# A change to a kernel

A Trainium2 kernel in raw Bass. Each change is traced through the code before it is run; then its result is given, and at the end why.

## The inputs

From the reference program:

~~~python
D_MODEL = 1024
BATCH = 1
SEQ = 1024
DEPTH = 1
D_MIX = D_MODEL
ATTN_WIDTH = D_MIX // 2
CONV_WIDTH = D_MIX - ATTN_WIDTH
DV = 128
N_ATTN_HEADS = ATTN_WIDTH // DV
DK = DV // 2
ROT_DIM = DK // 4
ROPE_THETA = 500000.0
Q_COLS = N_ATTN_HEADS * 2 * DK
K_COLS = N_ATTN_HEADS * 2 * DK
V_COLS = N_ATTN_HEADS * DV
IN_COLS = Q_COLS + K_COLS + V_COLS + 3 * CONV_WIDTH
CONV_K = 3
Q_BLOCK = 128
NORM_EPS = 1e-6
N_GROUPS = 4
EXPERTS_PER_GROUP = 8
N_EXPERTS = N_GROUPS * EXPERTS_PER_GROUP
TOP_K = 2
D_FF_EXPERT = D_MODEL // 2
MOE_BLOCK = 256
kernel_name = "hymba_diffattn_shortconv_hiermoe"
_drawn_inputs = setup_inputs
def setup_inputs(seed: int = 0) -> dict:
    key = jax.random.key(seed)
    ks = jax.random.split(key, 24)
    f32 = jnp.float32
    def nrm(k, shape, scale):
        return jax.random.normal(k, shape, f32) * scale
    def gain(k, shape):
        return 1.0 + 0.02 * jax.random.normal(k, shape, f32)
    x = jax.random.normal(ks[0], (BATCH, SEQ, D_MODEL), f32)
    offsets = jax.random.randint(ks[1], (BATCH, 1), 0, 1024, dtype=jnp.int32)
    positions = (offsets + jnp.arange(SEQ, dtype=jnp.int32)[None, :]).astype(jnp.int32)
    return {
        "x": x,
        "positions": positions,
        "attn_norm_gain": gain(ks[2], (DEPTH, D_MODEL)),
        "w_in": nrm(ks[3], (DEPTH, D_MODEL, IN_COLS), D_MODEL ** -0.5),
        "q_norm_gain": gain(ks[4], (DEPTH, DK)),
        "k_norm_gain": gain(ks[5], (DEPTH, DK)),
        "lambda_q1": nrm(ks[6], (DEPTH, DK), 0.1),
        "lambda_k1": nrm(ks[7], (DEPTH, DK), 0.1),
        "lambda_q2": nrm(ks[8], (DEPTH, DK), 0.1),
        "lambda_k2": nrm(ks[9], (DEPTH, DK), 0.1),
        "subln_gain": gain(ks[10], (DEPTH, DV)),
        "conv_w": nrm(ks[11], (DEPTH, CONV_K, CONV_WIDTH), CONV_K ** -0.5),
        "conv_out_gain": gain(ks[12], (DEPTH, CONV_WIDTH)),
        "w_out": nrm(ks[13], (DEPTH, D_MIX, D_MODEL), D_MIX ** -0.5),
        "ffn_norm_gain": gain(ks[14], (DEPTH, D_MODEL)),
        "w_group_router": nrm(ks[15], (DEPTH, D_MODEL, N_GROUPS), D_MODEL ** -0.5),
        "w_expert_router": nrm(ks[16], (DEPTH, N_GROUPS, D_MODEL, EXPERTS_PER_GROUP), D_MODEL ** -0.5),
        "w_gate": nrm(ks[17], (DEPTH, N_EXPERTS, D_MODEL, D_FF_EXPERT), D_MODEL ** -0.5),
        "w_up": nrm(ks[18], (DEPTH, N_EXPERTS, D_MODEL, D_FF_EXPERT), D_MODEL ** -0.5),
        "w_down": nrm(ks[19], (DEPTH, N_EXPERTS, D_FF_EXPERT, D_MODEL), D_FF_EXPERT ** -0.5),
    }
def setup_inputs(seed=0):
    import zlib
    import numpy as np
    out = dict(_drawn_inputs(seed))
    spreads = {}
    factors = {'q_norm_gain': 3.172,
     'k_norm_gain': 3.496,
     'lambda_q1': 2.882,
     'lambda_k2': 6.07,
     'subln_gain': 11.991,
     'conv_out_gain': 10.747,
     'ffn_norm_gain': 6.108}
    for name, (base, spread) in spreads.items():
        noise = np.random.default_rng([zlib.crc32(name.encode()), seed]).standard_normal(out[name].shape)
        drawn = base * np.exp(spread * noise) if base else spread * noise
        out[name] = __import__('jax').numpy.asarray(drawn.astype(out[name].dtype))
    for name, factor in factors.items():
        out[name] = (out[name] * factor).astype(out[name].dtype)
    return out
~~~

## The kernel

This version passes the check below. Parts that the changes do not touch are left out, as marked.

~~~python
from contextlib import ExitStack
import concourse.bass as bass
from concourse import mybir
F32 = mybir.dt.float32
F32R = mybir.dt.float32r
BF16 = mybir.dt.bfloat16
U32 = mybir.dt.uint32
I32 = mybir.dt.int32
ALU = mybir.AluOpType
ACT = mybir.ActivationFunctionType
AX = mybir.AxisListType
P = 128
T = 1024
D = 1024
NT = T // P
KC = D // P
# ... lines 17 to 23 stand in the diff
FIRST = 5
EARLY = ((), (0,), (1,), (2,), (3, 4), (5,), (6,), ())
CONV = 512
# ... lines 27 to 59 left out
        self.eng, self.sem, self.n, self.start, self.i, self.steps = eng, sem, 0, 0, None, 0
# ... lines 61 to 75 left out
def layer_kernel(nc, x, positions, attn_norm_gain, w_in, q_norm_gain, k_norm_gain, lambda_q1,
# ... lines 77 to 79 left out
    with ctx:
# ... lines 81 to 84 left out
        def at(name, kb, shape, dtype=F32):
            return nc.alloc_sbuf_tensor_at(name, shape, dtype, offset=base + int(kb * KB))
        ps = ctx.enter_context(nc.psum_tensor("banks", [P, 8, 512], F32))
        def sem(name):
            return ctx.enter_context(nc.semaphore(name))
        xn2_rows = nc.dram_tensor("xn2_rows", [T, D], F32, kind="Internal").ap()
# ... lines 91 to 110 left out
        rstd_x = at("rstd_x", 4.0625, [P, NT])
# ... lines 112 to 120 left out
        xT_hi = [at(f"xT_hi{h}", 8 + 32 * h, [P, KC, T // 2], F32R) for h in range(2)]
        xT_lo = [at(f"xT_lo{h}", 24 + 32 * h, [P, KC, T // 2], F32R) for h in range(2)]
        kvq = at("kvq", 72, [P, NT, 2048])
        kvq_r = at("kvq_r", 72, [P, NT, 2048], F32R)
# ... lines 125 to 131 stand in the diff
        q_hi = at("q_hi", 164, [P, KC, 3 * P], F32R)
        c_raw = [at(f"c_raw{b}", 176 + 4 * b, [P, KC, P]) for b in range(2)]
        c_lo = [at(f"c_lo{b}", 176 + 4 * b, [P, KC, P], F32R) for b in range(2)]
        c_hi = [at(f"c_hi{b}", 184 + 4 * b, [P, KC, P], F32R) for b in range(2)]
# ... lines 136 to 144 left out
        wo_hi = [at(f"wo_hi{n}", 40 - 32 * n, [P, CT, D], F32R) for n in range(2)]
        wo_lo = [at(f"wo_lo{n}", 56 - 32 * n, [P, CT, D], F32R) for n in range(2)]
        wo_raw = [at(f"wo_raw{n}", 56 - 32 * n, [P, CT, D]) for n in range(2)]
# ... lines 148 to 157 left out
        h_sb = [at(f"h_sb{b}", 184 + 4 * b, [P, D]) for b in range(2)]
        hn = at("hn", 192, [P, KC, P])
        hnT = at("hnT", 196, [P, KC, P])
        gain2 = at("gain2", 200, [P, D])
        w_route = at("w_route", 204, [P, KC, GROUPS + E])
# ... lines 163 to 178 left out
        h_rstd = at("h_rstd", 206.875, [P, 2])
# ... lines 180 to 182 left out
        rows = [at(f"rows{b}", 160 + 4 * b, [SLOTS, KC, P]) for b in range(2)]
        rT_hi = [at(f"rT_hi{b}", 168 + 3 * b, [P, KC, SLOTS], F32R) for b in range(2)]
        rT_lo = [at(f"rT_lo{b}", 174 + 3 * b, [P, KC, SLOTS], F32R) for b in range(2)]
# ... lines 186 to 189 left out
        y_sb = [at(f"y_sb{b}", 192 + 4 * b, [SLOTS, D]) for b in range(2)]
        table_i = at("table_i", 200, [SLOTS, BLOCKS], U32)
        table_w = at("table_w", 200.25, [SLOTS, BLOCKS])
        spare_xT = at("spare_xT", 168, [P, KC, SLOTS])
# ... lines 194 to 218 left out
        gain2_c = place(at, kept, "gain2_c", [P, KC])
# ... lines 220 to 222 left out
        table_summed = sem("table_summed")
# ... lines 224 to 227 left out
        def load_part(eng, e, q, buffer, done):
            if q < 4:
                rows_of = (w_gate, w_up)[q % 2][0, bass.ds(e, 1)].rearrange("a (p c) n -> p (a c) n", c=KC)
# ... lines 231 to 243 left out
        s.x_rows, s.positions, s.attn_norm_gain, s.w_in = x_rows, positions, attn_norm_gain, w_in
# ... lines 245 to 247 left out
        s.w_group_router, s.w_expert_router, s.out_rows, s.xn2_rows = w_group_router, w_expert_router, out_rows, xn2_rows
        s.cos2, s.sin2, s.qk_gain, s.conv_taps, s.sub_gain = cos2, sin2, qk_gain, conv_taps, sub_gain
        s.neg_lam, s.neg_half, s.ones_col, s.eps_qk, s.eps_o = neg_lam, neg_half, ones_col, eps_qk, eps_o
# ... lines 251 to 257 stand in the diff
        s.wo_hi, s.wo_lo, s.wo_raw, s.probs, s.probs1, s.q_dup = wo_hi, wo_lo, wo_raw, probs, probs1, q_dup
        s.mapsT, s.qt_hi, s.qt_lo, s.ma_hi, s.ma_lo = mapsT, qt_hi, qt_lo, ma_hi, ma_lo
        s.mc_hi, s.mc_lo, s.h_sb, s.hn, s.hnT = mc_hi, mc_lo, h_sb, hn, hnT
        s.gain2, s.w_route, s.logits, s.o_sb, s.o_sq, s.inv_var = gain2, w_route, logits, o_sb, o_sq, inv_var
        s.qk_ss, s.qk_rstd, s.neg_max, s.sums, s.inv_sums = qk_ss, qk_rstd, neg_max, sums, inv_sums
        s.ratio, s.o_ss, s.o_rstd, s.h_ss, s.h_rstd = ratio, o_ss, o_rstd, h_ss, h_rstd
        s.load_tile, s.load_part = load_tile, load_part
        s.landed, s.used = landed, used
        s.at, s.in_slot, s.entry, s.places_a, s.chosen_a = at, in_slot, entry, places_a, chosen_a
# ... lines 267 to 272 left out
        s.loaded, s.table_parts, s.table_summed, s.table_i = loaded, table_parts, table_summed, table_i
# ... lines 274 to 278 left out
        s.rows_in = [sem(f"rows_in{b}") for b in range(2)]
        x = experts(nc, sem, s)
        front(nc, sem, s, x, spare_blocks(nc, sem, s, x))
def front(nc, sem, s, later, spare):
# ... lines 283 to 285 left out
    gain1_in = sem("gain1_in")
# ... lines 287 to 293 left out
    gain2_in = sem("gain2_in")
    route_in = sem("route_in")
    h_stored = [sem(f"h_stored{b}") for b in range(2)]
    hn_stored = sem("hn_stored")
# ... lines 298 to 300 left out
    xn_ready = sem("xn_ready")
# ... lines 302 to 309 left out
    q_hi_ready = sem("q_hi_ready")
    q_lo_ready = sem("q_lo_ready")
    c_hi_ready = sem("c_hi_ready")
    c_lo_ready = sem("c_lo_ready")
# ... lines 314 to 355 left out
    wo_lo_ready = sem("wo_lo_ready")
    half_done = sem("half_done")
# ... lines 358 to 363 stand in the diff
    routed = sem("routed")
    route_consts = sem("route_consts")
# ... lines 366 to 373 left out
    dve_own = sem("dve_own")
# ... lines 375 to 397 left out
    def tile_head(g):
        return TILES[g // HEADS], g % HEADS
# ... lines 400 to 413 left out
        return xT[t // 4][:, :, t % 4 * P:(t % 4 + 1) * P]
    def wo_at(w, k):
# ... lines 416 to 423 stand in the diff
        if g < 2:
            return 0, g
# ... lines 426 to 444 left out
    def h_bank(i, part):
        return 7 if i < NT - 2 else 2 * part
    def count_cols(i):
        return ps[:, 1, i * E:(i + 1) * E]
    CNT = slice(NT * E, (NT + 1) * E)
# ... lines 450 to 456 stand in the diff
            def load_x(t):
                sp.dma_start(s.x_stage[t][:], s.x_rows[t * P:(t + 1) * P, :]).then_inc(x_in[(t + 2) // 2 if t > 1 else t], 16)
            def load_q(h):
                for j, col in enumerate((COL_Q, COL_K, COL_V)):
                    sp.dma_start(s.q_raw[:, :, j, :], w_in_pc[:, :, h * P + col:h * P + col + P]).then_inc(qw_in, 16)
            def load_c(j):
                col = (COL_C, COL_U, COL_B)[j % 3] + j // 3 * P
                sp.dma_start(s.c_raw[j % 2][:], w_in_pc[:, :, col:col + P]).then_inc(cw_in[j % 2], 16)
            def load_h(i):
                t = TILES[i]
                sp.dma_start(s.h_sb[i % 2][:], s.x_rows[t * P:(t + 1) * P, :]).then_inc(h_in[i % 2], 16)
            def load_wo(n):
                sp.dma_start(s.wo_raw[n][:], s.w_out[0].rearrange("(k p) n -> p k n", p=P)[:, n * CT:(n + 1) * CT, :]).then_inc(wo_in[n], 16)
# ... lines 470 to 476 stand in the diff
                load_q(0)
                for m, g in enumerate((s.q_norm_gain, s.k_norm_gain)):
                    for n in range(2):
                        sp.dma_start(s.qk_gain[:, m, n, :], g[0:1, :].to_broadcast([P, DK])).then_inc(small_in, 16)
                for j, g in enumerate(s.lambdas):
                    sp.dma_start(s.lam4[:, j, :], g[0:1, :].to_broadcast([P, DK])).then_inc(small_in, 16)
# ... lines 483 to 508 left out
            sp.dma_start(s.gain2[:], s.ffn_norm_gain[0:1, :].to_broadcast([P, D])).then_inc(gain2_in, 16)
# ... lines 510 to 515 left out
            for i in range(NT):
                t, b = TILES[i], i % 2
# ... lines 518 to 521 left out
                if i == NT - 1:
                    sp.wait_ge(half_done, 4 * NT - 2)
                    for j in range(CONV_KEYS[0], CONV_KEYS[1]):
# ... lines 525 to 539 stand in the diff
            sp.wait_ge(hn_stored, 16 * NT)
            for b in range(2):
# ... lines 542 to 544 left out
        def _(pool):
            own = Order(pool, pool_own)
            def rstd_x(t):
                pool.wait_ge(x_squared, t + 1)
                own.then(pool.tensor_scalar(s.ss_x[:, t:t + 1], s.ss_x[:, t:t + 1], 1.0 / D, EPS, ALU.mult, ALU.add))
                pool.tensor_tensor(s.rstd_x[:, t:t + 1], s.ss_x[:, t:t + 1], s.neg_half[:, t:t + 1], ALU.pow).then_inc(x_rstd_ready, 1)
            def rotate(p):
# ... lines 552 to 557 left out
                own.mark(pool.tensor_tensor(s.rot_a[:], qk[:, :, 0:ROT],
                                            s.cos2[:, i:i + 1, :].to_broadcast([P, 4, ROT]), ALU.mult))
                own.mark(pool.tensor_tensor(s.rot_b[:, :, 0:half], qk[:, :, half:ROT],
                                            s.sin2[:, i:i + 1, 0:half].to_broadcast([P, 4, half]), ALU.mult))
                own.then(pool.tensor_tensor(s.rot_b[:, :, half:ROT], qk[:, :, 0:half],
                                            s.sin2[:, i:i + 1, half:ROT].to_broadcast([P, 4, half]), ALU.mult))
# ... lines 564 to 582 left out
            def double_q(g):
# ... lines 584 to 591 left out
                pool.tensor_copy(s.q_dup[g % 2][:], q_of(t, h).unsqueeze(2).to_broadcast([P, 2, 2, DK])).then_inc(q_doubled, 1)
            def rstd_o(g):
                c = slice(g % 2, g % 2 + 1)
# ... lines 595 to 598 left out
            def rstd_h(i):
                c = slice(i % 2, i % 2 + 1)
                pool.wait_ge(h_squared, i + 1)
                if i == NT - 1:
                    pool.wait_ge(h_squared, i + 2)
                    own.then(pool.tensor_tensor(s.h_ss[:, c], s.h_ss[:, c], s.h_ss[:, 1 - i % 2:2 - i % 2], ALU.add))
                own.then(pool.tensor_tensor(s.h_rstd[:, c], s.h_ss[:, c], s.eps_qk[:, 0:1], ALU.add))
                pool.tensor_tensor(s.h_rstd[:, c], s.h_rstd[:, c], s.neg_half[:, 0:1], ALU.pow).then_inc(h_rstd_ready, 1)
# ... lines 607 to 618 left out
            for t in range(4):
                rstd_x(t)
# ... lines 621 to 625 left out
            rstd_x(4)
            rstd_x(5)
            for p in range(PROJ):
                rotate(p)
                rstd_qk(p)
                if p < 2:
                    rstd_x(6 + p)
# ... lines 633 to 641 left out
            def route_constants():
                own.then(iota(s.iota_f[:], [[1, E]], 0))
                pool.tensor_scalar(s.iota_f[:], s.iota_f[:], 1.0 / 64, None, ALU.mult).then_inc(route_consts, 1)
                for i in range(NT):
                    iota(s.tok[:, i:i + 1], [[0, 1]], TILES[i] * P - NO_TOKEN, 1).then_inc(route_consts, 1)
                iota(s.iota_r[:], [[1, SLOTS]], 0).then_inc(route_consts, 1)
                pool.wait_ge(route_in, 16 * (2 + GROUPS))
                pool.tensor_tensor(s.w_route[:], s.w_route[:], s.gain2_c[:].unsqueeze(2).to_broadcast([P, KC, GROUPS + E]),
# ... lines 650 to 661 left out
                    route_constants()
            rstd_o(SLOTS_2 - 2)
# ... lines 664 to 669 stand in the diff
            for b in range(2):
                pool.wait_ge(h_stored[b], 16 * (NT // 2))
            for e in range(2):
                pool.indirect_dma_start(
                    out=s.rows[e][:].rearrange("p c q -> p (c q)"), out_offset=None, in_=s.xn2_rows,
                    in_offset=bass.IndirectOffsetOnAxis(ap=s.table_i[:, e:e + 1], axis=0),
                    bounds_check=last_row, oob_is_err=False).then_inc(s.rows_in[e], 16)
# ... lines 677 to 681 left out
        def _(act):
            def square_x(t):
# ... lines 684 to 686 left out
                act.activation(s.squares[:], s.x_stage[t][:], ACT.Square, accum_out=s.ss_x[:, t:t + 1]).then_inc(x_squared, 1)
            def round_x(t):
                act.wait_ge(xn_turned, t + 1)
                act.copy(tile_of(s.xT_hi, t).rearrange("p (a c) q -> p a c q", a=2),
                         quad(x_banks(t)[1])).then_inc(xhi_ready, 1)
            def round_q(h):
# ... lines 693 to 705 stand in the diff
                if p >= 1:
                    act.wait_ge(ss_ready, p)
                act.activation(s.qk_sq[:], ps[:, p % 2, 0:256].rearrange("p (g d) -> p g d", g=4), ACT.Square,
                               scale=DK ** -0.5).then_inc(qk_squared, 1)
                act.copy(v_of(t, h), ps[:, p % 2, 256:384]).then_inc(v_copied, 1)
            def round_k(p):
                h, t = head_tile(p)
                act.wait_ge(k_turned, p + 1)
                act.copy(k_of(t, h), ps[:, 6 + p % 2, 0:256].rearrange("p (m q) -> p m q", m=2)).then_inc(k_hi_ready, 1)
            def copy_c(n):
# ... lines 716 to 719 left out
                act.copy(s.c_sb[:], ps[:, 2 + n % 2, :]).then_inc(c_copied, 1)
            def round_qt(g):
                act.wait_ge(q_turned, g + 1)
                act.copy(s.qt_hi[g % 2][:], ps[:, 5, 256:512].rearrange("p (m q) -> p m q", m=2)).then_inc(qt_hi_ready, 1)
# ... lines 724 to 729 left out
            def copy_maps(g, part):
                n = min(tile_head(g)[0] + 1 - 4 * part, 4)
                if part == 0:
# ... lines 733 to 735 left out
                act.copy(s.mapsT[:, 4 * part:4 * part + n, :], ps[:, 4, 0:n * P].rearrange("p (k q) -> p k q", q=P)).then_inc(
                    mapsB_copied if part else mapsA_copied, 1)
            def square_o(g):
# ... lines 739 to 742 left out
                act.activation(s.o_sq[:], ps[:, 5, 0:DV], ACT.Square, scale=s.inv_sums[:, g % 4, 0:1],
                               accum_out=s.o_ss[:, g % 2:g % 2 + 1]).then_inc(o_squared, 1)
            def round_oT(g):
                i, h = g // HEADS, g % HEADS
                act.wait_ge(o_turned, g + 1)
                if i >= 2 and h == 0:
                    act.wait_ge(half_done, 4 * (i - 1))
                act.activation(s.ma_hi[i % 2][:, h, :], o_turned_at(g), ACT.Identity, scale=s.sub_gain[:]).then_inc(oT_hi_ready, 1)
            def round_mc(i):
                t = TILES[i]
                act.wait_ge(bz_ready, 2 * CT - 1 if i == 0 else 2 * CT)
                if i >= 1:
                    act.wait_ge(half_done, 4 * i - 2)
                act.copy(s.mc_hi[:], s.mixC[:, :, t * P:(t + 1) * P]).then_inc(mc_hi_ready, 1)
            def square_h(i):
                b = i % 2
                act.wait_ge(h_ready, 2 * i + 2)
                if i >= 1:
                    act.wait_ge(hn_stored, 16 * i)
                act.activation(s.hn[:].rearrange("p c q -> p (c q)"), s.h_sb[b][:], ACT.Square, scale=D ** -0.5,
                               accum_out=s.h_ss[:, b:b + 1]).then_inc(h_squared, 1)
            def square_last_h(n):
                i, b = NT - 1, (NT - 1) % 2
                act.wait_ge(h_ready, 2 * i + n + 1)
                act.wait_ge(hn_stored, 16 * i)
                if n:
                    act.wait_ge(h_rstd_ready, i)
# ... lines 770 to 775 stand in the diff
                    act.wait_ge(routed, i)
                act.copy(s.hnT[:, 4 * part:4 * part + 4, :], ps[:, h_bank(i, part), :].rearrange("p (c q) -> p c q", q=P)).then_inc(hnT_copied, 1)
            def copy_logits(i):
                act.wait_ge(routed, i + 1)
                act.wait_ge(h_rstd_ready, i + 1)
                if i >= 2:
                    act.wait_ge(chosen, i - 1)
                act.activation(s.logits[:, i % 2, :], ps[:, 4, 128:128 + GROUPS + E], ACT.Identity,
                               scale=s.h_rstd[:, i % 2:i % 2 + 1]).then_inc(logits_copied, 1)
# ... lines 785 to 790 left out
            def round_wo_conv(m):
                act.wait_ge(wo_in[1], 16)
                act.wait_ge(taps_in, 16 * (CT + 1))
                act.activation(s.wo_hi[1][:, m, :], s.wo_raw[1][:, m, :], ACT.Identity, scale=s.conv_taps[:, m, 3:4]).then_inc(wo_hi_ready, 1)
            def split_hi(i):
                act.wait_ge(s.loaded[i], s.landed(i))
                act.copy(s.w_hi[i][:], s.raw[i][:]).then_inc(s.hi_ready, 1)
# ... lines 798 to 840 left out
            for g in range(SLOTS_2):
# ... lines 842 to 864 left out
                for k in chunks_at(g):
                    act.wait_ge(wo_in[0], 16)
                    act.copy(wo_at(s.wo_hi, k), wo_at(s.wo_raw, k)).then_inc(wo_hi_ready, 1)
# ... lines 868 to 876 left out
            for part in range(2):
                copy_hnT(NT - 2, part)
            round_oT(SLOTS_2 - 1)
# ... lines 880 to 895 stand in the diff
            exponent_top(NT - 1)
            act.wait_ge(mc_ready, NT)
# ... lines 898 to 904 left out
        def _(dve):
            own = Order(dve, dve_own)
            do = own.then
            def normalise(t):
# ... lines 909 to 929 stand in the diff
                    dve.wait_ge(qk_done, 2 * p)
                dve.tensor_tensor(s.qk_scaled[:], ps[:, p % 2, 0:256].rearrange("p (g d) -> p g d", g=4),
# ... lines 932 to 935 left out
            def scale_qk(p):
# ... lines 937 to 942 left out
                dve.tensor_tensor(s.k_tm[p % 2][:], s.qk_scaled[:, 2:4, :].unsqueeze(2).to_broadcast([P, 2, 2, DK]),
                                  rstd(1).unsqueeze(2).unsqueeze(3).to_broadcast([P, 2, 2, DK]), ALU.mult).then_inc(qk_done, 1)
                dve.tensor_tensor(q_of(t, h), s.qk_scaled[:, 0:2, :], rstd(0).unsqueeze(2).to_broadcast([P, 2, DK]),
                                  ALU.mult).then_inc(qk_done, 1)
            def low_k(p):
                h, t = head_tile(p)
                dve.wait_ge(k_hi_ready, p + 1)
                dve.tensor_tensor(k_of(t, h)[DK:], ps[DK:, 6 + p % 2, 0:256].rearrange("p (m q) -> p m q", m=2),
                                  k_of(t, h)[DK:].bitcast(F32), ALU.subtract).then_inc(k_ready, 1)
# ... lines 952 to 974 left out
            def low_qt(g):
                dve.wait_ge(qt_hi_ready, g + 1)
                dve.tensor_tensor(s.qt_lo[g % 2][:], ps[:, 5, 256:512].rearrange("p (m q) -> p m q", m=2),
                                  s.qt_hi[g % 2][:].bitcast(F32), ALU.subtract).then_inc(qt_ready, 1)
# ... lines 979 to 997 left out
            def low_oT(g):
                i, h = g // HEADS, g % HEADS
                dve.wait_ge(oT_hi_ready, g + 1)
                dve.scalar_tensor_tensor(s.ma_lo[i % 2][:, h, :], o_turned_at(g), s.sub_gain[:], s.ma_hi[i % 2][:, h, :].bitcast(F32),
                                         ALU.mult, ALU.subtract).then_inc(oT_ready, 1)
            def add_x(i, n):
                b = i % 2
                h = s.h_sb[b][:, half_cols(n)]
                dve.wait_ge(h_in[b], 16 * (i // 2 + 1))
                dve.wait_ge(half_done, 4 * i + n + 3)
                if i == 0:
                    dve.wait_ge(conv_rstd, 1)
                dve.scalar_tensor_tensor(h, ps[:, 6 + n, :], s.rstd_c[:, TILES[i]:TILES[i] + 1], h, ALU.mult, ALU.add).then_inc(h_ready, 1)
            def normalise_h(i, parts=(0, 1)):
                b = i % 2
                rows = lambda a: a.rearrange("p (q c) -> p q c", c=KC)
                dve.wait_ge(h_rstd_ready, i + 1)
                dve.wait_ge(gain2_in, 16)
                for n in range(2):
                    q = slice(n * P // 2, (n + 1) * P // 2)
                    if n in parts:
                        dve.scalar_tensor_tensor(s.hn[:].rearrange("p c q -> p q c")[:, q, :], rows(s.h_sb[b][:])[:, q, :], s.h_rstd[:, b:b + 1],
                                                 rows(s.gain2[:])[:, q, :], ALU.mult, ALU.mult).then_inc(hn_ready, 1)
            def low_mc(i):
                t = TILES[i]
                dve.wait_ge(mc_hi_ready, i + 1)
                dve.tensor_tensor(s.mc_lo[:], s.mixC[:, :, t * P:(t + 1) * P], s.mc_hi[:].bitcast(F32), ALU.subtract).then_inc(mc_ready, 1)
# ... lines 1025 to 1107 left out
            def low_wo_conv(m):
                dve.wait_ge(wo_hi_ready, m + 1)
                dve.scalar_tensor_tensor(s.wo_lo[1][:, m, :], s.wo_raw[1][:, m, :], s.conv_taps[:, m, 3:4],
                                         s.wo_hi[1][:, m, :].bitcast(F32), ALU.mult, ALU.subtract).then_inc(wo_lo_ready, 1)
            def split_lo(i):
                dve.wait_ge(s.hi_ready, i + 1)
                dve.tensor_tensor(s.w_lo[i % RING][:], s.raw[i % RING][:], s.w_hi[i % HI][:].bitcast(F32),
                                  ALU.subtract).then_inc(s.lo_ready, 1)
# ... lines 1116 to 1138 left out
            dve.wait_ge(gain1_in, 16)
# ... lines 1140 to 1160 left out
            for p in range(PROJ):
# ... lines 1162 to 1171 left out
                if p == 2:
                    dve.wait_ge(lam_exp, 1)
                    do(dve.tensor_tensor(s.neg_lam[:], s.lamd[:, 3:4], s.lamd[:, 2:3], ALU.subtract))
# ... lines 1175 to 1196 left out
            for g in range(SLOTS_2):
# ... lines 1198 to 1212 left out
                if i is not None and q >= 2:
                    add_x(i, q - 2)
                for k in chunks_at(g):
                    dve.wait_ge(wo_hi_ready, CT + k + 1)
                    dve.tensor_tensor(wo_at(s.wo_lo, k), wo_at(s.wo_raw, k), wo_at(s.wo_hi, k).bitcast(F32),
                                      ALU.subtract).then_inc(wo_lo_ready, 1)
# ... lines 1219 to 1230 left out
            normalise_h(NT - 2)
            fill_entries(0, FIRST)
            weigh_tokens(FIRST)
# ... lines 1234 to 1249 stand in the diff
            weigh_tokens(NT - 1)
            fill_entries(NT - 1, NT)
            place_tile(NT - 1)
            finish_parts()
            dve.wait_ge(s.table_summed, 1)
            do(dve.tensor_scalar(s.table_i[:, 0:E], ps[0:SLOTS, 3, 0:E], float(NO_TOKEN), None, add))
            dve.sem_inc(table_ready, 1)
            do(dve.tensor_copy(s.table_w[:, 0:E], ps[0:SLOTS, 3, E:2 * E]))
            dve.wait_ge(counted, 5)
            do(dve.tensor_copy(s.cnt[:], ps[:, 1, CNT]))
# ... lines 1260 to 1265 left out
        def _(pe):
            def turn_x(t):
                a, _ = x_banks(t)
                pe.wait_ge(xn_ready, t + 1)
                if t >= 2:
                    pe.wait_ge(xlo_ready, t - 1 if t < 5 else t)
                for c in range(KC):
                    ins = pe.transpose(ps[:, a + c // 4, (c % 4) * P:(c % 4 + 1) * P], s.xn[t % 2][:, c * P:(c + 1) * P], ident[:])
                ins.then_inc(xn_turned, 1)
# ... lines 1275 to 1294 stand in the diff
                    m, kind, h2 = unit(n - 2)
# ... lines 1296 to 1301 stand in the diff
                if 1 in parts:
                    ins.then_inc(unit_done, 1)
# ... lines 1304 to 1354 left out
            def turn_maps(g, part):
                t = tile_head(g)[0]
                if part == 0:
# ... lines 1358 to 1369 left out
                for j in range(4 * part, min(t + 1, 4 * part + 4)):
                    ins = pe.transpose(ps[:, 4, (j % 4) * P:(j % 4 + 1) * P], s.probs[g % 2][:, j * P:(j + 1) * P], ident[:])
                ins.then_inc(mapsB_turned if part else mapsA_turned, 1)
            def turn_o(g):
# ... lines 1374 to 1378 left out
                if g == BEFORE_LAST:
                    pe.wait_ge(h_ready, 2 * NT - 2)
                    pe.wait_ge(hnT_copied, 2 * (NT - 2))
# ... lines 1382 to 1393 left out
            def multiply_out(i, q):
# ... lines 1395 to 1405 left out
                if q == 1 and i >= 1:
                    pe.wait_ge(h_ready, 2 * i)
                    if i < NT - 1:
                        pe.wait_ge(hnT_copied, 2 * i)
# ... lines 1410 to 1422 left out
                ins.then_inc(half_done, 1)
            def turn_h(i, part):
                if i < NT - 2:
                    pe.wait_ge(h_ready, 2 * i + 2)
                    if part:
                        pe.wait_ge(hnT_copied, 2 * i + 1)
                else:
                    pe.wait_ge(h_ready, 2 * i + part + 1)
                    pe.wait_ge(exp_done[part], SLOTS_2)
                    if i == NT - 1:
                        pe.wait_ge(hnT_copied, 2 * i)
# ... lines 1434 to 1452 stand in the diff
                    for b in range(i + 1):
                        ins = pe.matmul(count_cols(i), s.before_b[:] if b == i else s.ones_b[:], s.chosen_a[:, b, :],
# ... lines 1455 to 1497 left out
            for g in range(SLOTS_2):
# ... lines 1499 to 1521 left out
                if turn_b_at(g) is not None:
                    route_tile(turn_b_at(g), g)
# ... lines 1524 to 1532 left out
            count_tile(FIRST)
            route_tile(NT - 2, None)
# ... lines 1535 to 1543 stand in the diff
            sum_table(FIRST + 1, NT - 1)
            count_tile(NT - 1)
            pe.wait_ge(placed, 3)
# ... lines 1547 to 1550 left out
            for n in range(WARM):
# ... lines 1552 to 1554 left out
def place(at, rooms, name, shape, dtype=F32):
# ... lines 1556 to 1580 left out
    x.which = place(s.at, large, "which", [P, TOP_K * NT, E])
    x.beyond = place(s.at, large, "beyond", [P, TOP_K * NT, MORE])
    return x
def spare_count(dve, do, s, x):
    mul, add = ALU.mult, ALU.add
    row = lambda a, k, m: a.unsqueeze(1).to_broadcast([P, k, m])
    col = lambda a, k, m: a.unsqueeze(2).to_broadcast([P, k, m])
# ... lines 1588 to 1592 left out
def spare_places(dve, do, s, x):
    mul, add, sub = ALU.mult, ALU.add, ALU.subtract
    row = lambda a, k, m: a.unsqueeze(1).to_broadcast([P, k, m])
    col = lambda a, k, m: a.unsqueeze(2).to_broadcast([P, k, m])
# ... lines 1597 to 1600 left out
def spare_choices(dve, do, s, x):
    n = TOP_K * NT
    mul, add = ALU.mult, ALU.add
    flat = lambda a: a.rearrange("p k t -> p (k t)")
    row = lambda a, k, m: a.unsqueeze(1).to_broadcast([P, k, m])
    col = lambda a, k, m: a.unsqueeze(2).to_broadcast([P, k, m])
# ... lines 1607 to 1615 left out
def spare_parts(dve, do, s, x):
# ... lines 1617 to 1619 left out
    col = lambda a, k, m: a.unsqueeze(2).to_broadcast([P, k, m])
    do(dve.tensor_tensor(x.in_slot[:], col(flat(s.slot[:]), n, SLOTS), s.iota_r[:].unsqueeze(1).to_broadcast([P, n, SLOTS]), eq))
    do(dve.tensor_tensor(x.in_block[:], col(x.first[:], n, SPARE), s.iota_b[:].unsqueeze(1).to_broadcast([P, n, SPARE]), eq))
    for k in range(TOP_K):
        part = slice(k * NT, (k + 1) * NT)
# ... lines 1625 to 1630 left out
def experts(nc, sem, s):
    ps = s.ps
    rows_in = s.rows_in
# ... lines 1634 to 1664 left out
    def gpsimd(pool):
        last_row = pool.to_reg(T - 1)
        def gather(e):
            pool.wait_ge(rows_turned[1], e - 1)
            pool.indirect_dma_start(
                out=s.rows[e % 2][:].rearrange("p c q -> p (c q)"), out_offset=None, in_=s.xn2_rows,
                in_offset=bass.IndirectOffsetOnAxis(ap=s.table_i[:, e:e + 1], axis=0),
                bounds_check=last_row, oob_is_err=False).then_inc(rows_in[e % 2], 16)
# ... lines 1673 to 1687 left out
    def scalar(act):
        def split_hi(i):
            if i >= HI:
                act.wait_ge(s.loaded[i % RING], s.landed(i))
                act.wait_ge(s.used, i - HI + 1)
                act.copy(s.w_hi[i % HI][:], s.raw[i % RING][:]).then_inc(s.hi_ready, 1)
        def round_rows(e, n):
            act.wait_ge(rows_turned[n], e + 1)
            act.copy(s.rT_hi[e % 2][:, half(n), :], turned_rows(e, n)).then_inc(rT_hi_ready, 1)
# ... lines 1697 to 1699 left out
        def round_hid(e):
            act.wait_ge(hid_turned, e + 1)
            act.copy(s.hidT_hi[e % 2][:], turned_hid()).then_inc(hT_hi_ready, 1)
        def copy_y(e):
# ... lines 1704 to 1706 left out
            act.copy(s.y_sb[e % 2][:].rearrange("p (a n) -> p a n", a=2), ps[0:SLOTS, 2:4, :]).then_inc(y_ready, 1)
# ... lines 1708 to 1730 left out
        act.copy(s.y_sb[(E - 1) % 2][:, 0:512], ps[0:SLOTS, 2, :]).then_inc(y_ready, 1)
    def vector(dve):
        own = Order(dve, spare_steps)
        def split_lo(i):
            if i >= AHEAD:
                dve.wait_ge(s.hi_ready, i + 1)
                dve.tensor_tensor(s.w_lo[i % RING][:], s.raw[i % RING][:], s.w_hi[i % HI][:].bitcast(F32),
                                  ALU.subtract).then_inc(s.lo_ready, 1)
        def low_rows(e, n):
            dve.wait_ge(rT_hi_ready, 2 * e + n + 1)
            dve.tensor_tensor(s.rT_lo[e % 2][:, half(n), :], turned_rows(e, n), s.rT_hi[e % 2][:, half(n), :].bitcast(F32),
                              ALU.subtract).then_inc(rT_lo_ready, 1)
# ... lines 1743 to 1749 left out
        def low_hid(e):
            dve.wait_ge(hT_hi_ready, e + 1)
            dve.tensor_tensor(s.hidT_lo[e % 2][:], turned_hid(), s.hidT_hi[e % 2][:].bitcast(F32),
                              ALU.subtract).then_inc(hT_lo_ready, 1)
# ... lines 1754 to 1779 left out
    def tensor(pe):
        def turn_rows(e, n):
            if n == 0:
                pe.wait_ge(rows_in[e % 2], (e // 2 + 1) * 16)
# ... lines 1784 to 2000 left out
~~~

## The check

Each version is built for the chip and then run in the instruction-level simulator with its race detector on. The run must end, and the outputs must be finite and agree with the reference within bounds. A version can fail by a data race, a semaphore race, a deadlock, NaN or inf, wrong values, a read of memory that it has not written, or a refusal by the build. The simulator fills memory that was never written with NaN and refuses most reads of bytes that still belong to an earlier tile.

## Change 1, to the kernel above

~~~diff
--- before.py
+++ after.py
@@ -17,7 +17,6 @@
 HEADS = 4
 DV = 128
 DK = 64
-PIECES = 4
 UNITS = 24
 UNIT_AFTER = (-1, 2, 5, 6, 7, 7, 9, 11, 13, 14, 15, 15, 17, 19, 21, 22, 23, 23, 24, 25, 26, 27, 28, 31)
 TILES = (3, 7, 6, 5, 4, 2, 1, 0)
@@ -125,7 +124,7 @@
         mixC = at("mixC", 136, [P, CT, T])
         x_stage = [at(f"x_stage{t}", 76 + 8 * (NT - 1 - t), [P, D]) for t in range(NT)]
         xn = [at(f"xn{b}", 72 + 8 * b, [P, D]) for b in range(2)]
-        gain1 = at("gain1", 88, [P, D])
+        gain1_c = at("gain1_c", 3.8125, [P, KC])
         squares = at("squares", 96, [P, D])
         q_raw = at("q_raw", 152, [P, KC, 3, P])
         q_lo = at("q_lo", 152, [P, KC, 3 * P], F32R)
@@ -251,7 +250,7 @@
         s.rstd_c, s.pos_i, s.rstd_x, s.ss_x, s.ang, s.angc = rstd_c, pos_i, rstd_x, ss_x, ang, angc
         s.turns, s.lam4, s.lamt, s.posf, s.freqs, s.lamd = turns, lam4, lamt, posf, freqs, lamd
         s.xT_hi, s.xT_lo, s.kvq, s.kvq_r, s.mixC = xT_hi, xT_lo, kvq, kvq_r, mixC
-        s.x_stage, s.xn, s.gain1, s.squares = x_stage, xn, gain1, squares
+        s.x_stage, s.xn, s.gain1_c, s.squares = x_stage, xn, gain1_c, squares
         s.q_raw, s.q_lo, s.q_hi, s.c_raw, s.c_lo, s.c_hi = q_raw, q_lo, q_hi, c_raw, c_lo, c_hi
         s.c_sb, s.cu, s.conv_sq, s.bz_sq = c_sb, cu, conv_sq, bz_sq
         s.qk_scaled, s.qk_sq, s.rot_a, s.rot_b, s.k_tm = qk_scaled, qk_sq, rot_a, rot_b, k_tm
@@ -358,6 +357,7 @@
     h_ready = sem("h_ready")
     h_squared = sem("h_squared")
     h_rstd_ready = sem("h_rstd_ready")
+    last_scaled = sem("last_scaled")
     hn_ready = sem("hn_ready")
     hn_turned = sem("hn_turned")
     hnT_copied = sem("hnT_copied")
@@ -416,8 +416,6 @@
         return w[k // CT][:, k % CT, :]
     def score_cols(m, n):
         return ps[:, 2 * m:2 * m + 2, :].rearrange("p a n -> p (a n)")[:, 0:n]
-    def piece(a, n):
-        return a[:, n * (KC // PIECES):(n + 1) * (KC // PIECES)]
     def half_cols(half):
         return slice(half * 512, (half + 1) * 512)
     def fill_at(g):
@@ -450,7 +448,7 @@
     BEFORE_LAST = SLOTS_2 - 2
     CONV_KEYS = (7, 11)
     AHEAD = 2
-    WARM = 24
+    WARM = 16
     with nc.Block() as block:
         @block.sync
         def _(sp):
@@ -470,7 +468,7 @@
             with nc.allow_non_contiguous_dma(reason="positions and gains, a few hundred words"):
                 sp.dma_start(s.pos_i[:], s.positions[0].rearrange("(t p) -> p t", p=P)).then_inc(pos_in, 16)
                 load_x(0)
-                sp.dma_start(s.gain1[:], s.attn_norm_gain[0:1, :].to_broadcast([P, D])).then_inc(gain1_in, 16)
+                sp.dma_start(s.gain1_c[:], s.attn_norm_gain[0].rearrange("(c p) -> p c", p=P)).then_inc(gain1_in, 16)
                 for t in range(1, 4):
                     load_x(t)
                 load_c(0)
@@ -525,15 +523,14 @@
                         s.load_tile(sp, j)
                 sp.wait_ge(h_ready, 2 * i + 2)
                 sp.dma_start(s.out_rows[t * P:(t + 1) * P, :], s.h_sb[b][:]).then_inc(h_stored[b], 16)
-                if i == NT - 1:
-                    break
                 sp.wait_ge(hn_ready, 2 * i + 2)
                 sp.dma_start(s.xn2_rows[t * P:(t + 1) * P, :], s.hn[:].rearrange("p c q -> p (c q)")).then_inc(hn_stored, 16)
                 if i + 2 < NT:
                     sp.wait_ge(h_stored[b], 16 * (i // 2 + 1))
                     sp.wait_ge(hn_turned, 2 * i + 2)
                     load_h(i + 2)
-            sp.wait_ge(half_done, 4 * NT)
+            for e in range(2):
+                sp.wait_ge(s.rows_in[e], 16)
             for i in range(CONV_KEYS[1], RING):
                 s.load_tile(sp, i)
             later.sync(sp)
@@ -664,6 +661,12 @@
             rstd_h(NT - 2)
             rstd_o(SLOTS_2 - 1)
             rstd_h(NT - 1)
+            for n in range(2):
+                q = slice(n * P // 2, (n + 1) * P // 2)
+                hn = s.hn[:].rearrange("p c q -> p q c")[:, q, :]
+                pool.wait_ge(last_scaled, n + 1)
+                pool.wait_ge(gain2_in, 16)
+                pool.tensor_tensor(hn, hn, s.gain2[:].rearrange("p (q c) -> p q c", c=KC)[:, q, :], ALU.mult).then_inc(hn_ready, 1)
             last_row = pool.to_reg(T - 1)
             pool.wait_ge(table_ready, 1)
             pool.wait_ge(hn_stored, 16 * NT)
@@ -693,13 +696,18 @@
                 act.wait_ge(qw_in, 48 * (h + 1))
                 if h >= 1:
                     act.wait_ge(projected, NT * h)
-                for n in range(PIECES):
-                    act.copy(piece(s.q_hi, n), piece(s.q_raw, n).rearrange("p c j n -> p c (j n)")).then_inc(q_hi_ready, 1)
+                for c in range(KC):
+                    act.activation(s.q_hi[:, c, :], s.q_raw[:, c, :, :].rearrange("p j n -> p (j n)"), ACT.Identity,
+                                   scale=s.gain1_c[:, c:c + 1]).then_inc(q_hi_ready, 1)
             def round_c(j):
                 act.wait_ge(cw_in[j % 2], 16 * (j // 2 + 1))
                 if j >= 2:
                     act.wait_ge(unit_done, last_unit(j - 2) + 1)
-                act.copy(s.c_hi[j % 2][:], s.c_raw[j % 2][:]).then_inc(c_hi_ready, 1)
+                if j == 0:
+                    act.wait_ge(gain1_in, 16)
+                for c in range(KC):
+                    act.activation(s.c_hi[j % 2][:, c, :], s.c_raw[j % 2][:, c, :], ACT.Identity,
+                                   scale=s.gain1_c[:, c:c + 1]).then_inc(c_hi_ready, 1)
             def take_projection(p):
                 h, t = head_tile(p)
                 act.wait_ge(projected, p + 1)
@@ -770,6 +778,14 @@
                 c = 1 - b if n else b
                 act.activation(s.hn[:].rearrange("p c q -> p (c q)")[:, half_cols(n)], s.h_sb[b][:, half_cols(n)], ACT.Square,
                                scale=D ** -0.5, accum_out=s.h_ss[:, c:c + 1]).then_inc(h_squared, 1)
+            def scale_last_h():
+                act.wait_ge(h_rstd_ready, NT)
+                act.wait_ge(h_squared, NT + 1)
+                for n in range(2):
+                    q = slice(n * P // 2, (n + 1) * P // 2)
+                    act.activation(s.hn[:].rearrange("p c q -> p q c")[:, q, :],
+                                   s.h_sb[(NT - 1) % 2][:].rearrange("p (q c) -> p q c", c=KC)[:, q, :], ACT.Identity,
+                                   scale=s.h_rstd[:, (NT - 1) % 2:(NT - 1) % 2 + 1]).then_inc(last_scaled, 1)
             def copy_hnT(i, part):
                 act.wait_ge(hn_turned, 2 * i + part + 1)
                 if i >= 1 and part == 0:
@@ -880,16 +896,14 @@
             exponent_gates(FIRST)
             exponent_top(FIRST)
             copy_logits(NT - 2)
+            square_last_h(0)
             exponent_gates(NT - 2)
-            square_last_h(0)
             copy_hnT(NT - 1, 0)
             square_last_h(1)
             copy_hnT(NT - 1, 1)
             exponent_top(NT - 2)
+            scale_last_h()
             copy_logits(NT - 1)
-            act.wait_ge(hn_ready, 2 * NT)
-            act.dma_start(s.xn2_rows[TILES[NT - 1] * P:(TILES[NT - 1] + 1) * P, :],
-                          s.hn[:].rearrange("p c q -> p (c q)")).then_inc(hn_stored, 16)
             act.wait_ge(pv_done, SLOTS_2)
             split_hi(0)
             exponent_gates(NT - 1)
@@ -909,21 +923,21 @@
                 dve.wait_ge(x_rstd_ready, t + 1)
                 if t >= 2:
                     dve.wait_ge(xn_turned, t - 1)
-                dve.scalar_tensor_tensor(s.xn[t % 2][:], s.x_stage[t][:], s.rstd_x[:, t:t + 1], s.gain1[:],
-                                         ALU.mult, ALU.mult).then_inc(xn_ready, 1)
+                dve.tensor_scalar(s.xn[t % 2][:], s.x_stage[t][:], s.rstd_x[:, t:t + 1], None, ALU.mult).then_inc(xn_ready, 1)
             def low_x(t):
                 wide = lambda a: a.rearrange("p (a c) q -> p a c q", a=2)
                 dve.wait_ge(xhi_ready, t + 1)
                 dve.tensor_tensor(wide(tile_of(s.xT_lo, t)), quad(x_banks(t)[1]), wide(tile_of(s.xT_hi, t)).bitcast(F32), ALU.subtract).then_inc(xlo_ready, 1)
             def low_q(h):
-                for n in range(PIECES):
-                    dve.wait_ge(q_hi_ready, PIECES * h + n + 1)
-                    dve.tensor_tensor(piece(s.q_lo, n), piece(s.q_raw, n).rearrange("p c j n -> p c (j n)"),
-                                      piece(s.q_hi, n).bitcast(F32), ALU.subtract).then_inc(q_lo_ready, 1)
+                for c in range(KC):
+                    dve.wait_ge(q_hi_ready, KC * h + c + 1)
+                    dve.scalar_tensor_tensor(s.q_lo[:, c, :], s.q_raw[:, c, :, :].rearrange("p j n -> p (j n)"), s.gain1_c[:, c:c + 1],
+                                             s.q_hi[:, c, :].bitcast(F32), ALU.mult, ALU.subtract).then_inc(q_lo_ready, 1)
             def low_c(j):
-                dve.wait_ge(c_hi_ready, j + 1)
-                dve.tensor_tensor(s.c_lo[j % 2][:], s.c_raw[j % 2][:], s.c_hi[j % 2][:].bitcast(F32),
-                                  ALU.subtract).then_inc(c_lo_ready, 1)
+                for c in range(KC):
+                    dve.wait_ge(c_hi_ready, KC * j + c + 1)
+                    dve.scalar_tensor_tensor(s.c_lo[j % 2][:, c, :], s.c_raw[j % 2][:, c, :], s.gain1_c[:, c:c + 1],
+                                             s.c_hi[j % 2][:, c, :].bitcast(F32), ALU.mult, ALU.subtract).then_inc(c_lo_ready, 1)
             def apply_gain(p):
                 dve.wait_ge(v_copied, p + 1)
                 if p >= 1:
@@ -1234,16 +1248,15 @@
             fill_entries(FIRST, FIRST + 1)
             place_tile(FIRST)
             finish_parts()
+            add_x(NT - 1, 0)
             choose_group(NT - 2)
-            add_x(NT - 1, 0)
+            add_x(NT - 1, 1)
             choose_first(NT - 2)
-            add_x(NT - 1, 1)
             choose_second(NT - 2)
             weigh_tokens(NT - 2)
             fill_entries(NT - 2, NT - 1)
             place_tile(NT - 2)
             finish_parts()
-            normalise_h(NT - 1)
             choose_group(NT - 1)
             choose_first(NT - 1)
             choose_second(NT - 1)
@@ -1275,20 +1288,20 @@
             def project(p):
                 h, t = head_tile(p)
                 hi, lo = tile_of(s.xT_hi, t), tile_of(s.xT_lo, t)
-                pe.wait_ge(q_lo_ready, PIECES * (h + 1))
                 if p < NT:
                     pe.wait_ge(xlo_ready, p + 1)
                 if p >= 2:
                     pe.wait_ge(qk_read, p - 1)
                 o = ps[:, p % 2, 0:3 * P]
                 for c in range(KC):
+                    if t == 0:
+                        pe.wait_ge(q_lo_ready, KC * h + c + 1)
                     pe.matmul(o, hi[:, c, :], s.q_hi[:, c, :], start=(c == 0), stop=False)
                     pe.matmul(o, hi[:, c, :], s.q_lo[:, c, :], start=False, stop=False)
                     ins = pe.matmul(o, lo[:, c, :], s.q_hi[:, c, :], start=False, stop=(c == KC - 1))
                 ins.then_inc(projected, 1)
             def multiply_unit(n, parts=(0, 1)):
                 j, half = block_of(n), unit(n)[2]
-                pe.wait_ge(c_lo_ready, j + 1)
                 if n < 3:
                     pe.wait_ge(xlo_ready, 4 * half + 4)
                 if n >= 2 and 0 in parts:
@@ -1296,6 +1309,7 @@
                     pe.wait_ge({"c": c_copied, "u": cu_ready, "b": bz_ready}[kind], 2 * m + h2 + 1)
                 o, w_hi, w_lo = ps[:, 2 + n % 2, :], s.c_hi[j % 2], s.c_lo[j % 2]
                 for c in [c for part in parts for c in range(part * KC // 2, (part + 1) * KC // 2)]:
+                    pe.wait_ge(c_lo_ready, KC * j + c + 1)
                     pe.matmul(o, w_hi[:, c, :], s.xT_hi[half][:, c, :], start=(c == 0), stop=False)
                     pe.matmul(o, w_hi[:, c, :], s.xT_lo[half][:, c, :], start=False, stop=False)
                     ins = pe.matmul(o, w_lo[:, c, :], s.xT_hi[half][:, c, :], start=False, stop=(c == KC - 1))
@@ -1434,19 +1448,20 @@
                 for c in range(4):
                     ins = pe.transpose(ps[:, h_bank(i, part), c * P:(c + 1) * P], s.h_sb[i % 2][:, (4 * part + c) * P:(4 * part + c + 1) * P], ident[:])
                 ins.then_inc(hn_turned, 1)
-            def route_tile(i, g):
+            def route_tile(i, g, parts=(0, 1)):
                 if i == 0:
                     pe.wait_ge(route_consts, NT + 3)
                 else:
                     pe.wait_ge(logits_copied, i)
-                pe.wait_ge(hnT_copied, 2 * i + 2)
+                pe.wait_ge(hnT_copied, 2 * i + parts[-1] + 1)
                 if i < NT - 2:
                     pe.wait_ge(oT_ready, g - 1)
                 else:
                     pe.wait_ge(mapsA_copied, SLOTS_2)
-                for c in range(KC):
+                for c in [4 * part + c for part in parts for c in range(4)]:
                     ins = pe.matmul(ps[:, 4, 128:128 + GROUPS + E], s.hnT[:, c, :], s.w_route[:, c, :], start=(c == 0), stop=(c == KC - 1))
-                ins.then_inc(routed, 1)
+                if 1 in parts:
+                    ins.then_inc(routed, 1)
             def count_first():
                 pe.wait_ge(summed_a, 1)
                 for i in range(FIRST):
@@ -1535,9 +1550,10 @@
             multiply_out(NT - 1, 2)
             multiply_out(NT - 1, 3)
             turn_h(NT - 1, 0)
+            route_tile(NT - 1, None, (0,))
             turn_h(NT - 1, 1)
+            route_tile(NT - 1, None, (1,))
             count_tile(NT - 2)
-            route_tile(NT - 1, None)
             pe.wait_ge(placed, 1)
             sum_table(0, FIRST + 1)
             pe.wait_ge(placed, 2)
~~~

### Trace

**Step 1. The hunks in order.**
1. `PIECES` goes.
2. `gain1` (4 KiB at 88) becomes `gain1_c`, [P, KC], 32 bytes at 3.8125 KiB; the handle in `s` follows.
3. New semaphore `last_scaled`; `piece` goes; `WARM` 24 to 16.
4. SP loads `gain1_c` as "(c p) -> p c".
5. SP now stores the last `xn2_rows` tile, and waits on `rows_in` instead of `half_done` 32.
6. Pool multiplies `hn` by `gain2` for the last tile and increments `hn_ready`.
7. ACT `round_q` and `round_c` scale by `gain1_c`, with one increment per chunk.
8. ACT gets `scale_last_h`; `square_last_h(0)` moves up; the ACT store of `xn2_rows` goes.
9. DVE `normalise` loses the gain; `low_q` and `low_c` run per chunk; `add_x` moves up; `normalise_h(NT - 1)` goes.
10. PE waits per chunk; `route_tile(NT - 1)` is split around `turn_h(NT - 1, 1)`.

**Step 2. Does the gain fold keep the values?** `turn_x` transposes `xn[:, c*P:(c+1)*P]`, so partition p of chunk c holds feature 128c + p. `gain1_c[p, c]` holds gain 128c + p. Scaling weight row (p, c) gives the same product as scaling that feature of x. The definition of `w_in_pc` is left out, but its p, c indexing must match `xT` for the passing product to be right.

**Step 3. High and low weights.** `q_hi[:, c]` is the rounded raw × gain, and `q_lo` is raw × gain − `q_hi`. `q_lo` shares 152 KiB with `q_raw`; chunk c is 3·128·4 = 1536 bytes in both, so each write covers exactly the bytes that the instruction itself reads. `c_lo` over `c_raw` is the same at 512 bytes per chunk. A [P, 1] scalar per partition is legal on both engines.

**Step 4. Counts for q and c.** `round_q(h)` gives 8 increments; `low_q` waits for 8h + c + 1, hence 1 to 8 for h = 0 and 9 to 16 for h = 1. `low_c` waits for 8j + c + 1, as does `multiply_unit` on `c_lo_ready`. `project` waits only at t == 0. `if p < NT: pe.wait_ge(xlo_ready, p + 1)` together with `act.wait_ge(projected, NT * h)` fits t running 0 to 7 within a head, and later tiles come behind the first in PE's program order. `head_tile` itself is left out.

**Step 5. Is `gain1_c` loaded before use?** `round_c(0)` waits for `gain1_in`, and DVE has `dve.wait_ge(gain1_in, 16)`. Whether `round_c(0)` precedes `round_q(0)` on ACT, and what else lies near 3.8125 KiB, stands in omitted lines. Neither can be decided.

**Step 6. The split routing.** PE runs `turn_h(7, 0)`, then routing part 0 with waits `logits_copied` 7 and `hnT_copied` 15, then `turn_h(7, 1)`, then part 1 with `hnT_copied` 16. The chain stays in bank 4; the transposes go to `h_bank`, banks 0 and 2. On PSUM clearing, the Trainium skill's PSUM page confines a first matmul's clear to its own bank and quadrants, so the transpose between the parts does not break the sum. Part 0 reads `hnT[:, 0:4]`; ACT's later copy writes chunks 4 to 7, which are disjoint. `routed` rises once, to 8.

**Step 7. Can the new order deadlock?** ACT: `copy_logits(6)`, `square_last_h(0)` (`h_ready` 15, `hn_stored` 112), gates, `copy_hnT(7, 0)`. DVE's `add_x(7, 0)` needs `half_done` 31, and `add_x(7, 1)` needs 32; both matmul groups stand before `turn_h(7, 0)` on PE. `choose_group(6)` needs logits copied earlier. `count_tile(6)` now follows the routing, which needs only the `hnT` copies and earlier work. No cycle shows in the printed lines.

**Step 8. `h_squared` and `hn` on the last tile.** Tiles 0 to 6 give 7 increments and the last gives 2, so `act.wait_ge(h_squared, NT + 1)` at 9 is met exactly by both squares. `h_rstd_ready` 8 comes from `rstd_h(7)`. Only then does `scale_last_h` overwrite `hn`, half by q, and Pool follows at `last_scaled` 1 and 2. The earlier store's read of `hn` is closed by `hn_stored` 112.

**Step 9. Two engines increment `hn_ready`.** DVE supplies 14 and Pool 2. Could Pool's satisfy an earlier SP wait? Pool's follow `last_scaled`, which follows `hn_stored` 112, which follows SP's own wait for 14. The earlier waits are past by then.

**Step 10. SP's replaced wait.** `half_done` 32 is gone, yet SP has passed `h_ready` 16, and `add_x(7, 1)` waits for `half_done` 32 before that increment, so PE has finished with the `wo` buffers. Pool issues both first gathers without waiting for loads from 11 on; SP then continues.

**Step 11. What did removing `normalise_h(NT - 1)` from DVE also remove?** It was the last read of `gain2`, on DVE itself, ahead of DVE's later writes. Now Pool does that read: `pool.tensor_tensor(hn, hn, s.gain2[:].rearrange(...)[:, q, :], ALU.mult)`. Which later tensors share those bytes? `gain2 = at("gain2", 200, [P, D])` covers 200 to 204 KiB. `table_i = at("table_i", 200, ...)` and `table_w = at("table_w", 200.25, ...)` lie inside it. Pool's n = 0 trip reads q 0 to 63, that is `gain2` elements 0 to 511, 200 to 202 KiB, on all partitions. Both tables start in that range.

**Step 12. Who orders DVE's table write after Pool's read?** DVE does `dve.wait_ge(s.table_summed, 1)`, then writes `s.table_i[:, 0:E]` and `s.table_w[:, 0:E]`. Upstream stand PE's sums, DVE's tile 7 choices and ACT's `copy_logits(7)`. ACT issues that after `scale_last_h`, without waiting for Pool's multiply. Pool's multiply signals only `hn_ready`, whose printed wait in this phase is SP's, leading to `hn_stored`, then to Pool's own wait. Pool's `table_ready` wait points the other way, from the DVE write to Pool. ACT's old `hn_ready` wait is deleted too. Pool's earlier `h_rstd_ready` increment precedes the multiply and cannot cover it.

**Step 13. Could omitted code close this?** The printed Pool run from `rstd_h(NT - 1)` to the `table_ready` wait has no other increment, so only a wait on `hn_ready` 15 or more, or on the final `hn_stored`, in the table path could close it. Bodies such as `finish_parts` and the code around `table_summed` are left out. In the old version DVE's program order together with its waits on its own later instructions made such a wait unnecessary, and no printed hunk adds one. The long routing chain probably makes the Pool read finish earlier in time, but this is no ordering, and the engines synchronise only through semaphores.

**Step 14. Weighing.** The arithmetic, counts and chain split hold, and no deadlock shows. The one fault found is the overlap at 200 KiB: Pool reads `gain2` while DVE may write `table_i` and `table_w`, with no semaphore between them. It does not depend on the schedule for a detector that follows semaphore order. The forecast is a data race, with the omitted bodies as the remaining doubt.

Verdict before the run: it fails with a data race (chance of passing: 10 in 100).

### Result

The version failed with a data race.

~~~text
RaceCondition: Single-core race (core 0)
WRITE(table_i_212) without proper synchronization with prior op READ(gain2_141) which is Pool instruction #367, but this WRITE is only synchronized with Pool instructions through #366.
Prior Instruction I-1528 :  PL TensorTensor wait:S[gain2_in]>=16 out=[dt.float32@hn_139_set:[[1024, 128], [1, 64], [128, 8]]] in=[dt.float32@hn_139_set:[[1024, 128], [1, 64], [128, 8]], dt.float32@gain2_141_set:[[1024, 128], [1, 512]]] op=AluOpType.mult  update:S[hn_ready]++1
Current Instruction I-5690 : DVE TensorScalarPtr wait:S[table_summed]>=1 out=[dt.uint32@table_i_212_set:[[53, 96], [1, 32]]] in=[dt.float32@banks_set+1536:[[4096, 96], [1, 32]], 1024] op0=AluOpType.add reverse0=False op1=AluOpType.bypass reverse1=False apply_transpose=False is_tensor_scalar_addr=False is_scalar_tensor_tensor=False is_tensor_tensor_scan=False negate_second_output=False  update:S[dve_own]++1
~~~

## Trying a fix

Steps 11 to 13 found this: READ(gain2_141) is Pool's instruction #367, I-1528, signalling only hn_ready; WRITE(table_i_212) is DVE's I-5690, ordered through #366. DVE must wait for hn_ready 16 before its first table write; that covers table_w too, and keeps Pool's multiply.

~~~diff
--- before.py
+++ after.py
@@ -1265,4 +1265,5 @@
             place_tile(NT - 1)
             finish_parts()
+            dve.wait_ge(hn_ready, 2 * NT)
             dve.wait_ge(s.table_summed, 1)
             do(dve.tensor_scalar(s.table_i[:, 0:E], ps[0:SLOTS, 3, 0:E], float(NO_TOKEN), None, add))
~~~

DVE supplies 14 increments and Pool two, so 16 proves both halves of gain2 read before either table is written. Pool reaches its multiplies before its table_ready wait, and they need nothing that DVE does after the new wait, so no cycle arises. The remaining risk is a later fault hidden by this one, perhaps from ACT's deleted hn_ready wait or the left-out tensor places; passing is likely. Chance of passing: 85 in 100.

The patched version passed the check.

The pass confirms the missing wait was the fault the message reported; the patched version was not run on a chip. The patch cures it and keeps the gain multiply on Pool. A count of 15 would cover both tables, since the second multiply reads 202 to 204 KiB; 16 also holds DVE for that one.

## Why change 1 failed

The deciding rule is that different engines are ordered only by semaphores, as the Trainium skill's architecture page says. Before the change, DVE's own `normalise_h(NT - 1)` read `gain2` ahead of DVE's table writes, and DVE's waits in between on its own later instructions protected the shared bytes.

On a chip the hazard is real: a table write landing early would put table entries in place of gains for the last tile's `hn`. The long routing chain makes that unlikely in time (not run).

The trace in hindsight. Steps 11 to 13 decided it, and they hold. The message confirms the step 12 remark that Pool's earlier `h_rstd_ready` increment cannot cover the multiply.

The result settles step 13's doubt: no omitted line orders Pool's first multiply before DVE's table write. The pass of the patched version also settles, for the checker, step 5's open points on `gain1_c` placement and loading and step 4's reliance on the omitted `head_tile`. Step 2 rested on the omitted `w_in_pc` and is supported the same way.

When the last read of a buffer moves from one engine to another, list the tensors that later share its bytes and find a semaphore, a chain of them or an explicit drain that puts the new reader's completion before each of their writers, since the old engine's waits on its own instructions no longer cover them.
